# A change to a kernel

A Trainium2 kernel in raw Bass. Each change is traced through the code before it is run; then its result is given, and at the end why.

## The inputs

From the reference program:

~~~python
D_MODEL = 2048
BATCH = 1
SEQ = 256
DEPTH = 1
CHUNK = 64
PLE_DIM = 256
DN_HEADS = 16
DN_HEAD_DIM = 128
DN_WIDTH = DN_HEADS * DN_HEAD_DIM
SHORT_CONV = 4
CONV_CH = D_MODEL
CONV_KERNEL = 31
N_BRANCHES = 2
EPS = 1e-6
IN_SIZES = (3 * DN_WIDTH,
            DN_WIDTH,
            DN_HEADS,
            DN_HEADS,
            2 * CONV_CH,
            CONV_CH,
            N_BRANCHES * D_MODEL)
IN_COLS = sum(IN_SIZES)
N_HEADS = 16
QK_NOPE_DIM = 128
ROPE_DIM = 64
V_HEAD_DIM = 128
Q_LORA_RANK = 512
KV_LORA_RANK = 512
MLA_WIDTH = N_HEADS * V_HEAD_DIM
CONV_WIDTH = D_MODEL
CONV_K = 3
ROPE_THETA = 10000.0
RMS_EPS = 1e-6
BLOCK_Q = 128
IN_SPLIT = [
    Q_LORA_RANK,
    KV_LORA_RANK,
    ROPE_DIM,
    MLA_WIDTH,
    CONV_WIDTH,
    CONV_WIDTH,
    CONV_WIDTH,
    CONV_WIDTH,
    D_MODEL,
    D_MODEL,
]
IN_TOTAL = sum(IN_SPLIT)
_drawn_inputs = setup_inputs
def setup_inputs(seed=0):
    out = dict(first_inputs(seed))
    for name, value in second_inputs(seed + 1).items():
        if name != "x":
            out[name + "_2"] = value
    return out
def setup_inputs(seed=0):
    import zlib
    import numpy as np
    out = dict(_drawn_inputs(seed))
    spreads = {}
    factors = {'b_gate': 8.0,
     'b_dw': 2.892,
     'ln_b': 6.536,
     'pre_norm_g_2': 2.822,
     'q_a_norm_g_2': 8.0,
     'kv_a_norm_g_2': 8.0,
     'post_norm_g_2': 5.432}
    for name, (base, spread) in spreads.items():
        noise = np.random.default_rng([zlib.crc32(name.encode()), seed]).standard_normal(out[name].shape)
        drawn = base * np.exp(spread * noise) if base else spread * noise
        out[name] = __import__('jax').numpy.asarray(drawn.astype(out[name].dtype))
    for name, factor in factors.items():
        out[name] = (out[name] * factor).astype(out[name].dtype)
    return out
~~~

## The kernel

This version passes the check below. Parts that the changes do not touch are left out, as marked.

~~~python
from contextlib import ExitStack
import concourse.bass as bass
from concourse import mybir
ALU = mybir.AluOpType
ACT = mybir.ActivationFunctionType
AX = mybir.AxisListType
F32 = mybir.dt.float32
F32R = mybir.dt.float32r
I32 = mybir.dt.int32
P = 128
TOK = 256
TT = TOK // P
D = 2048
KT = D // P
# ... lines 15 to 27 left out
HEADS, DK = 16, 128
SEQ_CHUNK = 64
GH = 4
TURNS = [h for m in range(GH // 2) for h in (m, m + GH // 2)]
TAPS = 31
LEVELS = 5
NCH = TOK // SEQ_CHUNK
SCAN = 2 * (NCH - 1)
CHUNK_ROWS = [slice(c * SEQ_CHUNK, (c + 1) * SEQ_CHUNK) for c in range(TOK // 2 // SEQ_CHUNK)]
EARLY, LATE = slice(0, SEQ_CHUNK // 2), slice(SEQ_CHUNK // 2, SEQ_CHUNK)
BLK = SEQ_CHUNK // 2
BLOCKS = [slice(b * BLK, (b + 1) * BLK) for b in range(P // BLK)]
# ... lines 40 to 91 left out
OUT_SQ = 16
# ... lines 93 to 116 left out
def plan():
# ... lines 118 to 142 left out
    for name, iters, chunks, blocks in order:
        phases[name] = Phase(k, len(halves), b, iters, chunks, blocks)
        for _ in range(iters):
            for n, size in chunks:
                halves += [(k, x, size) for x in range(n)]
                k += 1
            b += blocks
    return phases, halves
# ... lines 151 to 156 stand in the diff
    return 2 * ((j + (base == OP_X1)) % 2)
class Chain:
    def __init__(self, eng, sem):
        self.eng, self.sem, self.n = eng, sem, 0
    def inc(self, ins):
        ins.then_inc(self.sem, 1)
        self.n += 1
    def wait(self, lag=0):
        if self.n > lag:
            self.eng.wait_ge(self.sem, self.n - lag)
    def link(self, ins):
        self.inc(ins)
        self.wait()
    def step(self):
        self.eng.sem_inc(self.sem, 1)
        self.n += 1
        self.wait()
# ... lines 174 to 178 left out
def build_layer(nc, t, out):
# ... lines 180 to 182 left out
    def sem(name):
        if name not in sems:
            sems[name] = ctx.enter_context(nc.semaphore(name))
        return sems[name]
# ... lines 187 to 208 left out
    with ctx:
# ... lines 210 to 212 left out
        same = sb("same", [P, P])
# ... lines 214 to 216 left out
        m1u = sb("m1u", [P, SEQ_CHUNK])
        tri_c, ident_c = sb("tri_c", [P, SEQ_CHUNK]), sb("ident_c", [P, SEQ_CHUNK])
# ... lines 219 to 243 left out
        with ExitStack() as st:
# ... lines 245 to 275 left out
            rows = s1("rows", [P, TOK])
            rdiag = s1("rdiag", [P, TT, P])
        with ExitStack() as st:
# ... lines 279 to 283 left out
            kT, us = s1("kT", [P, GH, TOK]), s1("us", [P, TT, GH, DK])
            ktok, qT = s1("ktok", [P, TT, GH, DK]), s1("qT", [P, GH, TOK])
            kbe, ke = s1("kbe", [P, TT, GH, DK]), s1("ke", [P, TT, GH, DK])
            vb = s1("vb", [P, TT, GH, DK])
            sz = s1("sz", [P, TT, GH, DK])
            wq4 = s1("wq4", [P, 3, GH, SHORT])
            dcol = s1("dcol", [P, 13, TT, GH])
# ... lines 291 to 295 left out
            decT, xs, bf, uinv, tinv = [s1(n, [P, TT, GH, SEQ_CHUNK]) for n in ("decT", "xs", "bf", "uinv", "tinv")]
            qkT = s1("qkT", [P, TT, GH, SEQ_CHUNK])
            state = s1("state", [P, GH, DK])
# ... lines 299 to 358 left out
        X = ctx.enter_context(nc.psum_tensor("aux", [P, 4, NB], F32))
# ... lines 360 to 362 left out
        def used(ph, hl, i=0):
# ... lines 364 to 368 left out
        def _(sp):
            def load(ph, cl, src, i=0, shape=None):
# ... lines 371 to 378 left out
                sp.dma_start(dst, src).then_inc(landed[k % RAW], 16)
# ... lines 380 to 383 left out
            def rows(src):
                return src.rearrange("r (k c) -> (r k) c", c=P)
            def place(r, n):
                slot, at = divmod(r * KT, P)
# ... lines 388 to 397 left out
            sp.dma_start(place(R_GPRE, 1), rows(t["g_pre"])).then_inc(sem("gpre_landed"), 16)
# ... lines 399 to 404 left out
            for r, name in ((R_LNG, "ln_g"), (R_LNB, "ln_b")):
                sp.dma_start(place(r, 1), rows(t[name])).then_inc(sem("rows_landed"), 16)
            sp.dma_start(place(R_GPRE2, 1), rows(t["pre_norm_g_2"].rearrange("(a n) -> a n", a=1))).then_inc(sem("rows_landed"), 16)
            sp.dma_start(place(R_CW2, TAPS2), rows(t["conv_w_2"])).then_inc(sem("rows_landed"), 16)
# ... lines 409 to 411 left out
            sp.dma_start(place(R_BDW, 1), rows(t["b_dw"])).then_inc(sem("rows_landed"), 16)
# ... lines 413 to 468 left out
        def _(pool):
# ... lines 470 to 530 left out
            c.wait()
# ... lines 532 to 534 left out
            c.wait()
            pool.sem_inc(sem("mask_ready"), 1)
            def read_quarters(land, src, landed):
                for q in range(P // TURN):
                    pool.dma_start(land[q * TURN:(q + 1) * TURN].rearrange("p (m c) -> p m c", c=P),
                                   src[:, q * P:(q + 1) * P].rearrange("(m t) c -> t m c", t=TURN)).then_inc(landed, 16)
            def turn(src, land, n):
                pool.dma_start(tok(turn_dram), src).then_inc(sem("turn_out"), 16)
# ... lines 543 to 597 left out
            def columns_k(i, first):
                heads = bass.ds(i * GH, GH)
                if not first:
                    pool.wait_ge(sem("scan_ready"), i * SCAN)
# ... lines 602 to 630 left out
            def reload(src, dst, ph, i, q):
                pool.wait_ge(w_used, used(ph, ph.hn - 7 + 2 * q, i))
                for n, r in enumerate(dst):
                    pool.dma_start(r[:, CT * q:CT * (q + 1), :].rearrange("p a b -> p (a b)"), src[n, q]).then_inc(sem(f"operand_landed{q}"), 16)
# ... lines 635 to 672 left out
            def load_gate(kind, j, n):
                src = gate_dram[kind, bass.ds(j, 1)].rearrange("a p n -> p (a n)")
                pool.dma_start(gth[n].rearrange("p t n -> p (t n)"), src).then_inc(sem(f"tile_landed{n}"), 16)
            pool.wait_ge(sem("gate_out"), 16 * 2 * NJ)
            pool.wait_ge(sem("qk_done"), NJ)
            load_gate(1, 0, 0)
            pool.wait_ge(sem("k_scaled"), NJ)
# ... lines 680 to 769 left out
        def _(act):
            c = Chain(act, sem("act_order"))
            A = nc.scalar.activation
            def split(h, i=0, hn=0, kn=0):
# ... lines 774 to 781 left out
                nc.scalar.copy(w_hi[:, h % HL, 0:n], raw[:, k % RAW, x * HALF:x * HALF + n]).then_inc(hi_ready, 1)
            def ahead(ph, hl, i=0):
                split(ph.h0 + hl + LEAD, i, ph.hn, ph.kn)
            def sig(ins, name, value):
                ins.then_inc(sem(name), 1)
                act.wait_ge(sem(name), value)
# ... lines 788 to 791 left out
            def stationary_hi(dst, kt, bank, scale_col, tr_sem, tr_value, hi_sem, hi_value):
                act.wait_ge(tr_sem, tr_value)
                c.inc(A(dst[:, kt], X[:, bank, 0:TOK], ACT.Copy, scale=scale_col[0]))
                sig(A(dst[:, kt + 1], X[:, bank, TOK:2 * TOK], ACT.Copy, scale=scale_col[1]), hi_sem, hi_value)
# ... lines 796 to 904 left out
            def z_block(j):
# ... lines 906 to 910 left out
                c.wait()
# ... lines 912 to 914 left out
            def z_steps(hl):
                if at_block(hl, 0) is not None:
                    z_block(at_block(hl, 0))
            for hl in range(ph.hn):
                ahead(ph, hl)
                z_steps(hl)
                if hl == LN_MEAN + 1:
                    act.wait_ge(sem("small_done"), SMALL_SUM)
                    sig(nc.scalar.copy(rows[:], X[:, 0, 0:TOK]), "rows_ready", 1)
                if hl == LN_MEAN + 2:
                    act.wait_ge(sem("small_done"), SMALL_MEAN)
                    sig(A(rows[:], X[:, 1, 0:TOK], ACT.Copy, scale=1.0 / PARTS), "rows_ready", 2)
            def z_steps_end(hl):
                z_steps(PH["ZB"].hn + hl)
            def own(ph, hl, i, first):
                for n, (evac, _, pad, (_, conv_end), silu, back) in enumerate(OWN_FIRST if first else OWN):
                    if hl == back + 1 and n < 2:
                        act.wait_ge(sem("tok_tr"), i * 2 + (n + 1))
                        if n:
                            if not first:
                                act.wait_ge(sem("k_scaled"), i)
                            for x in range(TT):
                                c.inc(nc.scalar.copy(ktok[:, x].rearrange("p h d -> p (h d)"), X[:, 2 + x]))
# ... lines 938 to 942 left out
                        sig(ins, "tok_ready", i * 2 + (n + 1))
                        c.wait()
                for n, (evac, _, pad, (_, conv_end), silu, back) in enumerate(OWN_FIRST if first else OWN):
# ... lines 946 to 953 left out
                    if hl == pad and first:
# ... lines 955 to 957 left out
                        c.inc(nc.scalar.copy(cpad[:, 0:2, SHORT - 1:], X[:, b].rearrange("p (a b) -> p a b", a=2)))
                        sig(nc.scalar.copy(cpad[:, 2:4, SHORT - 1:], X[:, b + 1].rearrange("p (a b) -> p a b", a=2)),
# ... lines 960 to 966 left out
            def first_taps(hl):
                for n, (_, _, _, (conv, _), _, _) in enumerate(OWN_FIRST):
# ... lines 969 to 981 left out
            def delta(hl, dv):
                if hl == 2:
                    act.wait_ge(sem("decay_done"), dv(1, 1))
                    sig(A(decT[:].rearrange("p t h i -> p (t h i)"), X[:, 0], ACT.Exp), "decT_ready", dv(1, 1))
# ... lines 986 to 989 left out
                if hl in (12, 14):
# ... lines 991 to 993 left out
                    for h in range(GH):
                        ins = A(vb[:, x, h], X[:, 1, h * DK:(h + 1) * DK], ACT.Copy, scale=dcol[:, 6, x, h:h + 1])
# ... lines 996 to 998 left out
                if hl == 13:
                    act.wait_ge(sem("uinv_ready"), dv(LEVELS, LEVELS))
                    for b, at in zip(BLOCKS, IN_CHUNK):
                        ins = nc.scalar.copy(uinv[b].rearrange("p t h i -> p (t h) i")[:, :, at], uinv_b[b])
                        if b is not BLOCKS[-1]:
                            c.inc(ins)
                    sig(ins, "u_diag", dv(1, 1))
                if hl == 16:
                    for x in range(TT):
                        act.wait_ge(sem("uw_done"), dv(4, x + 1))
                        sig(nc.scalar.copy(us[:, x].rearrange("p h d -> p (h d)"), X[:, x]), "u_ready", dv(2, x + 1))
                    for n, r in enumerate(CHUNK_ROWS):
                        act.wait_ge(sem("uw_done"), dv(4, TT + n + 1))
                        sig(nc.scalar.copy(wT[:, :, :, r].rearrange("p t h i -> p (t h) i"), X[:, 2 + n].rearrange("p (m i) -> p m i", i=SEQ_CHUNK)),
                            "w_ready", dv(2, n + 1))
                if hl in (18, 20, 22, 24):
                    n = (hl - 18) // 2
                    x, (rows, out_rows) = n // 2, scan_rows(n)
                    act.wait_ge(sem("o_done"), dv(4, n + 1))
                    for h in (0, GH // 2):
                        ins = nc.scalar.copy(otok[rows, x, h:h + GH // 2].rearrange("p h d -> p (h d)"), X[out_rows[h], 1, h * DK:(h + GH // 2) * DK])
# ... lines 1020 to 1022 left out
                    c.wait()
                if hl == 25:
                    sig(A(osq[:].rearrange("p t h d -> p (t h d)"), otok[:].rearrange("p t h d -> p (t h d)"), ACT.Square), "o_sq", dv(2, 1))
                if hl == 27:
                    act.wait_ge(sem("o_rstd"), dv(1, 1))
                    for x in range(TT):
                        for h in range(GH):
                            ins = A(otok[:, x, h], otok[:, x, h], ACT.Copy, scale=dcol[:, 10, x, h:h + 1])
# ... lines 1031 to 1057 left out
            for hl in range(ph.hn):
# ... lines 1059 to 1066 left out
                if hl == 2:
                    act.wait_ge(sem("ln_sq_used"), NJ)
                    sig(nc.scalar.copy(lnt[:, 0], X[:, 0, 0:TOK]), "ln_sq", NJ + 1)
                if hl == 5:
                    act.wait_ge(sem("small_done"), SMALL_RSTD)
                    sig(nc.scalar.copy(rows[:], X[:, 1, 0:TOK]), "rows_ready", 3)
                if hl in LN_HI:
# ... lines 1074 to 1077 left out
                    sig(nc.scalar.copy(luh[:].rearrange("p a b -> p (a b)"), y[:, CT * q:CT * (q + 1)].rearrange("p a b -> p (a b)")), "ln_hi", q + 1)
# ... lines 1079 to 1084 left out
            with act.Fori(1, NJ) as i:
                dv = lambda per, n: i * per + (n - per)
                for hl in range(ph.hn):
                    ahead(ph, hl, i)
                    delta(hl, dv)
# ... lines 1090 to 1094 left out
            for hl in range(ph.hn):
                ahead(ph, hl)
                delta(hl, dv)
# ... lines 1098 to 1109 left out
            for hl in range(ph.hn):
                ahead(ph, hl)
                if at_block(hl, 7) is not None and hl < ph.hn - 1:
# ... lines 1113 to 1122 left out
            sig(nc.scalar.copy(pTh[:].rearrange("p a b -> p (a b)"), X[:, 2]), "p_hi", 1)
# ... lines 1124 to 1127 left out
            for hl in range(ph.hn):
# ... lines 1129 to 1132 left out
                if at_block(hl, 0) is not None:
# ... lines 1134 to 1145 left out
            def projected(n):
# ... lines 1147 to 1149 left out
                c.wait()
                for x in range(TT):
                    nc.scalar.copy(e[:, x, 2 * n * NB:(2 * n + 1) * NB], acc[:, n, x]).then_inc(acc_free[n], 1)
# ... lines 1153 to 1234 left out
            def heads_evac(dst, bl, i, n=NB):
                act.wait_ge(w_used, used(ph, 2 * bl + 1, i))
                for x in range(TT):
                    nc.scalar.copy(dst(x), acc[:, bl % 2, x, 0:n]).then_inc(acc_free[bl % 2], 1)
# ... lines 1239 to 1325 left out
        def _(dve):
# ... lines 1327 to 1329 left out
            def sig(ins, name, value):
                ins.then_inc(sem(name), 1)
                dve.wait_ge(sem(name), value)
# ... lines 1333 to 1341 left out
            def over(ap, n):
                return ap.unsqueeze(2).to_broadcast([P, ap.shape[1], n])
            def rep(ap, n):
                return ap.unsqueeze(1).to_broadcast([P, n, ap.shape[1]])
            th = lambda tile: tile[:].rearrange("p t h d -> p (t h) d")
            col = lambda k: dcol[:, k].rearrange("p t h -> p (t h)")
# ... lines 1348 to 1354 left out
            chunks = lambda b: X[:, b].rearrange("p (m d) -> p m d", d=SEQ_CHUNK)
            blocks = lambda b: X[:, b, 0:TC2 * BLK].rearrange("p (m d) -> p m d", d=BLK)
            def gated(dst, tanh, s, done, free):
                dve.wait_ge(w_used, done)
                for x in range(TT):
                    V.scalar_tensor_tensor(dst(x), tanh(x), 1.0, acc[:, s, x], ALU.add, ALU.mult).then_inc(acc_free[s], 1)
# ... lines 1361 to 1363 left out
            c.wait()
# ... lines 1365 to 1420 left out
            def decays_in():
# ... lines 1422 to 1427 left out
                c.wait()
# ... lines 1429 to 1458 left out
            def gate_bias(kind, ph, bl, i, value):
                dve.wait_ge(sem("bias_landed"), 32 * value)
                dve.wait_ge(w_used, used(ph, 8 * bl + 7, i))
                for x in range(TT):
                    V.scalar_tensor_tensor((gtA, gtB)[kind][:, x], acc[:, kind, x], rstd(x), bgt[:, kind, :], ALU.mult, ALU.add).then_inc(acc_free[kind], 1)
            def tap(k, cur, src, w, out):
                c.wait(tap.apart - 1)
# ... lines 1466 to 1480 left out
            sig(V.tensor_tensor(stat[:, 0:2], stat[:, 40:42], stat[:, 42:44], ALU.add), "square_ready", SQ_X)
# ... lines 1482 to 1498 left out
            with dve.Fori(0, ph.iters) as i:
# ... lines 1500 to 1512 left out
                c.wait()
# ... lines 1514 to 1538 left out
            row4 = rep(rows[:], CT)
# ... lines 1540 to 1548 left out
            for hl in range(ph.hn):
                ahead(ph, hl)
                if at_block(hl, 1) is not None:
                    z_gate(at_block(hl, 1))
                if at_block(hl, 7) is not None:
                    gate_turned(at_block(hl, 7))
                conv_steps(steps, 16 + hl, 4, 44)
                if 16 + hl == 44:
                    c.wait()
# ... lines 1558 to 1562 left out
            def short_conv(hl, n, conv, conv_end, value, tap0):
# ... lines 1564 to 1568 left out
                for k, h in steps[len(steps) * (hl - conv) // m:len(steps) * (hl - conv + 1) // m]:
                    c.wait(GH - 1)
# ... lines 1571 to 1573 left out
                    else:
                        c.inc(V.scalar_tensor_tensor(cy[:, h], win, w, cy[:, h], ALU.mult, ALU.add))
                if hl == conv_end:
                    c.wait()
                    dve.sem_inc(sem("conv4_done"), 1)
            def own(ph, hl, i, tap0=0):
# ... lines 1580 to 1586 left out
                for n, (_, _, pad, (conv, conv_end), silu, back) in enumerate(OWN_FIRST if tap0 else OWN):
# ... lines 1588 to 1592 left out
                    if hl == silu and n < 2:
                        dve.wait_ge(sem("cth_ready"), i * 3 + (n + 1))
                        sig(V.scalar_tensor_tensor(flat((qT, kT)[n]), flat(cth), 1.0, flat(cy), ALU.add, ALU.mult), "s_ready", i * 2 + (n + 1))
                    if hl == back + 2 and n < 2:
                        dve.wait_ge(sem("tok_ready"), i * 2 + (n + 1))
                        sig(V.tensor_reduce(col(8 + n), cy[:].rearrange("p a n -> p (a n)").rearrange("p (m d) -> p m d", d=DK), AX.X, ALU.add),
                            "qk_square", i * 2 + (n + 1))
                if hl == 31:
                    dve.wait_ge(sem("decay_cols"), i + 1)
                    sig(V.tensor_tensor(th(gm), rep(tri_c[:], TC2), over(col(7), SEQ_CHUNK), ALU.mult), "gm_ready", i + 1)
            def z_silu(ph, i):
                dve.wait_ge(sem("tanh_ready"), i + (TANH_Z + 1))
                gated(lambda x: sz[:, x].rearrange("p h d -> p (h d)"), lambda x: sz[:, x].rearrange("p h d -> p (h d)"), 1, used(ph, 31, i), freed(ph, 3, i))
            def delta(hl, dv):
                if hl == 2:
# ... lines 1608 to 1614 stand in the diff
                    dve.wait_ge(sem("decT_ready"), dv(1, 1))
                    c.link(V.tensor_tensor(th(decT), th(decT), over(col(1), SEQ_CHUNK), ALU.mult))
                    sig(V.tensor_tensor(th(bf), chunks(2), th(decT), ALU.mult), "bf_ready", dv(1, 1))
                    c.link(V.tensor_tensor(th(xs), th(bf), rep(m1u[:], TC2), ALU.mult))
                    c.link(V.tensor_tensor(uinv_b, rep(ident_b[:], TC2), th(xs)[:, :, EARLY], ALU.subtract))
                    sig(V.tensor_tensor(uinv_b, uinv_b, th(xs)[:, :, LATE], ALU.subtract), "uinv_ready", dv(LEVELS, 1))
                    sig(V.transpose(tinv_b.rearrange("p m i -> p (m i)"), uinv_b.rearrange("p m i -> p (m i)")), "tinv_ready", dv(1, 1))
                for l in range(LEVELS):
# ... lines 1623 to 1629 left out
                    if hl == 7 + 2 * l:
# ... lines 1631 to 1633 left out
                        if l == LEVELS - 1:
                            for b in BLOCKS[::2]:
                                ins = V.tensor_scalar(th(uinv)[b, :, LATE], blocks(0)[b], -1.0, None, ALU.mult)
                                if b is BLOCKS[0]:
# ... lines 1638 to 1640 left out
                        sig(ins, "inv_ready", dv(LEVELS, l + 1))
                        if l < LEVELS - 1:
                            sig(V.transpose(uinv_b.rearrange("p m i -> p (m i)"), tinv_b.rearrange("p m i -> p (m i)")), "uinv_ready", dv(LEVELS, l + 2))
                        c.wait()
# ... lines 1645 to 1651 stand in the diff
                if V_CONV[0] <= hl <= V_CONV[1]:
                    short_conv(hl, 2, *V_CONV, dv(3, 3), 0)
                def v_silu(x):
                    dve.wait_ge(sem("cth_ready"), dv(3, 3))
                    at = slice(x * P, (x + 1) * P)
                    v = flat(cth).rearrange("p (h n) -> p h n", h=GH)[:, :, at]
                    sig(V.scalar_tensor_tensor(v, v, 1.0, cy[:, :, at], ALU.add, ALU.mult), "v_ready", dv(2, x + 1))
                if hl in (10, 11):
                    v_silu(hl - 10)
                for n in range(NCH):
                    x, (rows, out_rows) = n // 2, scan_rows(n)
# ... lines 1663 to 1669 stand in the diff
                        sig(ins, "scan_ready", dv(SCAN, 2 * n))
                        c.wait()
# ... lines 1672 to 1682 stand in the diff
                            c.wait()
                if hl == 25:
                    dve.wait_ge(sem("o_sq"), dv(2, 1))
                    sig(V.tensor_reduce(col(11), th(osq), AX.X, ALU.add), "o_square", dv(1, 1))
                if hl == 28:
                    dve.wait_ge(sem("o_sq"), dv(2, 2))
                    sig(V.tensor_tensor(th(otok), th(otok), th(sz), ALU.mult), "o_gated", dv(1, 1))
# ... lines 1690 to 1698 left out
            for hl in range(ph.hn):
# ... lines 1700 to 1712 left out
                if hl == 4:
# ... lines 1714 to 1716 left out
                    c.wait()
# ... lines 1718 to 1720 left out
                if hl in LN_SILU:
                    q = LN_SILU.index(hl)
                    dve.wait_ge(sem("ln_value"), 2 * CT * (q + 1))
                    sig(V.scalar_tensor_tensor(q4(y, q), lnt[:], 1.0, lnsq[:], ALU.add, ALU.mult), "ln_silu", q + 1)
# ... lines 1725 to 1733 left out
            c.link(V.memset(uinv[:], 0.0))
            c.restart()
            with dve.Fori(1, NJ) as i:
                dv = lambda per, n: i * per + (n - per)
                for hl in range(ph.hn):
                    ahead(ph, hl, i)
                    delta(hl, dv)
# ... lines 1741 to 1750 left out
            for hl in range(ph.hn):
                ahead(ph, hl)
                delta(hl, dv)
# ... lines 1754 to 1756 left out
            def merge(j):
# ... lines 1758 to 1760 left out
                sig(V.tensor_tensor(mtmp, mtmp, gy[:, :, j * NB:(j + 1) * NB], ALU.add), "m_ready", OP_M + j + 1)
            def merged_lo(hi, lo, j, base):
                for q in range(2):
                    dve.wait_ge(sem("m_hi"), 2 * (base + j) + q + 1)
                    kt = slice(CT * j + 2 * q, CT * j + 2 * q + 2)
                    sig(V.scalar_tensor_tensor(lo[:, kt], X[:, q].rearrange("p (a b) -> p a b", a=2), 0.5,
                                               hi[:, kt].bitcast(F32), ALU.mult, ALU.subtract), "m_lo", 2 * (base + j) + q + 1)
            def turned_lo(hi, lo, tile, j, base):
                for q in range(2):
                    dve.wait_ge(sem("m_hi"), 2 * (base + j) + q + 1)
                    kt = slice(CT * j + 2 * q, CT * j + 2 * q + 2)
# ... lines 1772 to 1776 left out
            for hl in range(ph.hn):
                ahead(ph, hl)
                if at_block(hl, 0) is not None:
                    merge(at_block(hl, 0))
                if at_block(hl, 7) is not None and hl < ph.hn - 1:
                    merged_turned(mtmpT, m_land, TURNS_YA, at_block(hl, 7), 0)
                if at_block(hl, 9) is not None:
# ... lines 1784 to 1788 left out
            def mix_gain(j):
                js = slice(j * NB, (j + 1) * NB)
# ... lines 1791 to 1793 left out
            for hl in range(ph.hn):
# ... lines 1795 to 1804 left out
                if at_block(hl, 1) is not None:
# ... lines 1806 to 1808 left out
            sig(V.tensor_reduce(stat[:, 4:6], squares(16), AX.X, ALU.add), "square_ready", SQ_MIX)
# ... lines 1810 to 1814 left out
            def residual(j):
                js = slice(j * NB, (j + 1) * NB)
                dve.wait_ge(sem(f"tile_landed{j % 2}"), 64 + 16 * (j // 2 + 1))
                c.inc(V.scalar_tensor_tensor(mix[:, 0, js], mix[:, 0, js], stat[:, 6:7], xres[:, j % 2, 0], ALU.mult, ALU.add))
# ... lines 1819 to 1831 left out
            def ple(j):
                js = slice(j * NB, (j + 1) * NB)
                dve.wait_ge(sem("tanh_ready"), TANH_PLE + j + 1)
                for x in range(TT):
                    V.scalar_tensor_tensor(e[:, x, js], pth[:, x], 1.0, e[:, x, js], ALU.add, ALU.mult).then_inc(acc_free[j % 2], 1)
# ... lines 1837 to 1855 left out
            def ple_last(x):
# ... lines 1857 to 1860 left out
                V.scalar_tensor_tensor(e[:, x, last], pth[:, x], 1.0, e[:, x, last], ALU.add, ALU.mult).then_inc(acc_free[1], 1)
# ... lines 1862 to 1965 left out
            for i in range(ph.iters):
                for hl in range(ph.hn):
# ... lines 1968 to 2011 left out
                    if hl in (30, 31):
                        steps = [(k, a) for k in range(TAPS2) for a in range(CT)]
                        for k, a in steps[6 * (hl - 30):6 * (hl - 29)]:
                            c.wait(CT - 1)
# ... lines 2016 to 2090 left out
            def last_gain(x):
                js = slice((NJ - 1) * NB, NJ * NB)
                at, total = OUT_SQ + NJ * x, stat[:, 60 + x:61 + x]
# ... lines 2094 to 2109 left out
        def _(pe):
            T = nc.tensor
            r1, r2 = (r1h, r1l), (r2h, r2l)
            def gemm(ph, hl, i, ops, kt0, bl, start, stop, n=NB, off=0, kts=2):
# ... lines 2114 to 2118 left out
                for k in range(kts):
                    at = slice(k * NB + off, k * NB + off + n)
# ... lines 2121 to 2129 left out
            def gemm_channels(ph, hl, i, ops, kt0, bl, start, stop):
# ... lines 2131 to 2135 left out
                for k in range(2):
                    for a in range(CT):
                        at = slice(k * NB + a * P, k * NB + (a + 1) * P)
# ... lines 2139 to 2142 left out
            def half_tile(ph, hl, x, ops):
# ... lines 2144 to 2149 left out
                for k in range(2):
                    at = slice(k * NB, (k + 1) * NB)
                    for m, (a, w) in enumerate(((ops[0], w_hi), (ops[0], w_lo), (ops[1], w_hi))):
                        ins = T.matmul(acc[:, s, x], a[:, 2 * q + k, x * P:(x + 1) * P], w[:, h % HL, at],
# ... lines 2154 to 2157 left out
            def narrow(ph, ops, n, bank):
                pe.wait_ge(lo_ready, LO_CREDIT + ph.h0 + 1)
                for kt in range(KT):
                    cols_ = slice(kt * n, (kt + 1) * n)
                    for m, (a, w) in enumerate(((ops[0], w_hi), (ops[0], w_lo), (ops[1], w_hi))):
                        ins = T.matmul(X[0:n, bank, 0:TOK], w[:, ph.h0 % HL, cols_], a[:, kt, :],
                                       start=kt == 0 and m == 0, stop=kt == KT - 1 and m == 2)
                ins.then_inc(w_used, 1)
            def narrow_tr(src, n, bank):
                for x in range(TT):
                    ins = T.transpose(X[:, bank, x * n:(x + 1) * n], src[0:n, x * P:(x + 1) * P], ident[0:n, 0:n])
                return ins
            def channels_first(src, bank):
                for a in range(CT):
                    for x in range(TT):
                        ins = T.transpose(X[:, bank + a // 2, (a % 2) * TOK + x * P:(a % 2) * TOK + (x + 1) * P],
                                          src(x, a), ident[:])
# ... lines 2175 to 2180 left out
            at = R_GPRE * KT % P
            T.transpose(X[:, 3, 0:KT], crow[at:at + KT, SLOT_GAINS], ident[at:at + KT, at:at + KT]).then_inc(sem("rows_tr"), 1)
# ... lines 2183 to 2201 left out
            def log_decays():
                pe.wait_ge(sem("mask_ready"), MASK_TRI)
                pe.wait_ge(sem("prep_ready"), PREP_GLOG)
                for x in range(TT):
                    T.matmul(X[:, 3, 64 + x * HEADS:64 + (x + 1) * HEADS], tri_incl[:], glog[:, x], start=True, stop=True)
                    T.matmul(X[:, 3, 96 + x * HEADS:96 + (x + 1) * HEADS], same[:], glog[:, x], start=True, stop=True)
                    for n in range(2):
                        at = 128 + (2 * x + n) * HEADS
                        ins = T.matmul(X[:, 3, at:at + HEADS], half_ones[:, n, :], glog[:, x], start=True, stop=True)
# ... lines 2211 to 2258 left out
            def part_sums(tile, kt):
                r = CHUNK_ROWS[kt % 2]
                return T.matmul(X[r, 0, 0:TOK], ones_mean[:, 0:SEQ_CHUNK], tile, start=kt < 2, stop=kt >= KT - 2)
            for hl in range(ph.hn):
# ... lines 2263 to 2268 left out
                if hl == LN_MEAN + 1:
                    pe.wait_ge(sem("rows_ready"), 1)
                    T.matmul(X[:, 1, 0:TOK], ones_mean[:], rows[:], start=True, stop=True).then_inc(sem("small_done"), 1)
            ph = PH["QKVZ"]
            def own(ph, hl, i):
                for n, (_, to_channels, _, _, _, back) in enumerate(OWN if i else OWN_FIRST):
# ... lines 2275 to 2277 left out
                    if hl == back and n < 2:
                        pe.wait_ge(sem("s_ready"), i * 2 + (n + 1))
                        for x in range(TT):
                            for h in range(GH):
# ... lines 2282 to 2291 stand in the diff
                    for b in range(len(BLOCKS)):
                        ins = T.matmul(X[BLOCKS[b], bank, m * BLK:(m + 1) * BLK], lhsT(m, b), rhs(m, b), start=True, stop=True)
                return ins
            def across(lhsT, rhs, src, dst):
                for m in range(len(PAIRS)):
                    for b in range(0, len(BLOCKS), 2):
                        ins = T.matmul(X[BLOCKS[b + dst], 0, m * BLK:(m + 1) * BLK], lhsT(m, b + src), rhs(m, b + src), start=True, stop=True)
# ... lines 2299 to 2301 left out
            def within(m, b):
                x, h = PAIRS[m]
                return bf[BLOCKS[b], x, h, IN_CHUNK[b]]
            def above(m, b):
                x, h = PAIRS[m]
                return bf[BLOCKS[b], x, h, LATE]
            def rows_of(tile):
# ... lines 2309 to 2315 stand in the diff
                if hl == 1:
                    if dv(2, 0):
                        pe.wait_ge(sem("oT_hi"), dv(2, 0))
# ... lines 2319 to 2325 stand in the diff
                            pe.wait_ge(sem("tinv_ready"), dv(1, 1))
                        else:
                            pe.wait_ge(sem("inv_ready"), dv(LEVELS, l))
                        if l < LEVELS - 1:
                            ins = per_block(0, within, block_of(tinv_b))
# ... lines 2331 to 2341 left out
                if hl in (11, 13):
                    x = (hl - 11) // 2
                    pe.wait_ge(sem("qkT_ready"), dv(1, 1))
# ... lines 2345 to 2347 left out
                    for h in range(GH):
                        at = h * TOK + x * P
                        ins = T.transpose(X[:, 1, h * DK:(h + 1) * DK], cth[:].rearrange("p a b -> p (a b)")[:, at:at + P], ident[:])
                    ins.then_inc(sem("v_tr"), 1)
                if hl == 15:
                    pe.wait_ge(sem("vb_ready"), dv(2, 2))
                    pe.wait_ge(sem("inv_ready"), dv(LEVELS, LEVELS))
# ... lines 2355 to 2362 stand in the diff
                        for n, r in enumerate(CHUNK_ROWS):
                            ins = T.matmul(X[:, 2 + n, m * SEQ_CHUNK:(m + 1) * SEQ_CHUNK], kbe[r, x, h], uinv[r, x, h], start=True, stop=True)
                            if (x, h) == PAIRS[-1]:
                                ins.then_inc(sem("uw_done"), 1)
                for n in range(NCH):
                    x, (rows, out_rows) = n // 2, scan_rows(n)
                    hs = [slice(h * DK, (h + 1) * DK) for h in range(GH)]
                    if hl == 16 + 2 * n and n:
                        pe.wait_ge(sem("scan_ready"), dv(SCAN, 2 * n - 1))
                        for h in TURNS:
                            ins = T.matmul(X[out_rows[h], 0, hs[h]], wT[:, x, h, rows], state[:, h], start=True, stop=True)
                        ins.then_inc(sem("scan_done"), 1)
                    if hl == 17 + 2 * n:
                        if n == 0:
                            pe.wait_ge(sem("u_ready"), dv(2, 2))
                            pe.wait_ge(sem("w_ready"), dv(2, 2))
                            pe.wait_ge(sem("qdT_ready"), dv(1, 1))
                        else:
                            pe.wait_ge(sem("scan_ready"), dv(SCAN, 2 * n))
                            pe.wait_ge(sem("o_ready"), dv(NCH, n))
# ... lines 2383 to 2394 stand in the diff
                    channels_first(lambda x, a: otok[:, x, a], 0).then_inc(sem("oT_tr"), 1)
            for hl in range(ph.hn):
                model_half(ph, hl, 0, r1)
                if hl < 2:
                    for q, tile in ((2 * hl, lnsq), (2 * hl + 1, lnt)):
# ... lines 2400 to 2414 left out
            for i in range(1, NJ):
                dv = lambda per, n: (i - 1) * per + n
                for hl in range(ph.hn):
                    model_half(ph, hl, i, r1)
                    if hl == 9:
                        pe.wait_ge(sem("inv_ready"), dv(LEVELS, 2))
                    if hl == 16:
                        pe.wait_ge(sem("u_ready"), dv(2, 2))
                        pe.wait_ge(sem("w_ready"), dv(2, 2))
# ... lines 2424 to 2430 stand in the diff
                if hl < 8:
                    pe.wait_ge(sem(f"operand_landed{hl // 2}"), 32)
                model_half(ph, hl, 0, r1)
                delta(hl, dv)
# ... lines 2435 to 2465 left out
            for hl in range(ph.hn):
# ... lines 2467 to 2470 left out
                for s, dst in ((1, lambda x: X[:, op_bank(OP_X1, n) + x]), (0, lambda x: acc[:, n, x])):
                    for x in range(TT):
                        for m, (a, w) in enumerate(((pTh, w_hi), (pTh, w_lo), (pTl, w_hi))):
# ... lines 2474 to 2533 left out
            for i in range(ph.iters):
                for hl in range(ph.hn):
# ... lines 2536 to 2554 left out
                    if hl == 11:
                        pe.wait_ge(acc_free[0], freed(ph, 2, i))
                        pe.wait_ge(sem("qrT_ready"), i + 1)
                        tiles = ((0, P, slice(0, P)), (1, TOK, slice(P, SCORES)))
                        for h in range(GH):
                            for x, keys, at in tiles:
                                T.matmul(X[:, h, at], qTn[:, h, x * P:(x + 1) * P], kTn[:, h, 0:keys], start=x == 0, stop=False)
                        for a in range(GH // 2):
                            for x, keys, at in tiles:
                                for h in (2 * a, 2 * a + 1):
                                    r = slice(h % 2 * ROPE, (h % 2 + 1) * ROPE)
                                    ins = T.matmul(X[:, h, at], qrT[r, a, x * P:(x + 1) * P], krT[r, 0:keys], start=False, stop=x == TT - 1)
# ... lines 2567 to 2630 left out
        for at in range(first, first + blocks * NB, NB):
# ... lines 2632 to 2645 left out
~~~

## The check

Each version is built for the chip and then run in the instruction-level simulator with its race detector on. The run must end, and the outputs must be finite and agree with the reference within bounds. A version can fail by a data race, a semaphore race, a deadlock, NaN or inf, wrong values, a read of memory that it has not written, or a refusal by the build. The simulator fills memory that was never written with NaN and refuses most reads of bytes that still belong to an earlier tile.

## Change 1, to the kernel above

~~~diff
--- before.py
+++ after.py
@@ -151,6 +151,10 @@
 def scan_rows(n):
     rows, other = CHUNK_ROWS[n % 2], CHUNK_ROWS[1 - n % 2]
     return rows, [rows if h < GH // 2 else other for h in range(GH)]
+PLACES = [(slice(0, 2 * SEQ_CHUNK), slice(0, 2 * SEQ_CHUNK), slice(0, GH // 2)),
+          (slice(0, SEQ_CHUNK), slice(SEQ_CHUNK, 2 * SEQ_CHUNK), slice(GH // 2, GH)),
+          (slice(SEQ_CHUNK, 2 * SEQ_CHUNK), slice(0, SEQ_CHUNK), slice(GH // 2, GH))]
+STATE_BANK = [0 if h < GH // 2 else 2 for h in range(GH)]
 def at_block(hl, lag):
     return (hl - lag) // 8 - 1 if hl >= 8 + lag and (hl - lag) % 8 == 0 else None
 def op_bank(base, j):
@@ -1608,7 +1612,12 @@
                     dve.wait_ge(sem("cols_ready"), dv(1, 1))
                     c.inc(V.tensor_tensor(th(kbe), th(ktok), over(col(4), DK), ALU.mult))
                 if hl == 2:
-                    sig(V.tensor_tensor(th(ke), th(ktok), over(col(5), DK), ALU.mult), "k_scaled", dv(1, 1))
+                    for dst, src, hs in PLACES:
+                        by = dcol[src, 5, :, hs].unsqueeze(3).to_broadcast([src.stop - src.start, TT, GH // 2, DK])
+                        ins = V.tensor_tensor(ke[dst, :, hs], ktok[src, :, hs], by, ALU.mult)
+                        if src is not PLACES[-1][1]:
+                            c.inc(ins)
+                    sig(ins, "k_scaled", dv(1, 1))
                     c.wait()
                 if hl == 3:
                     dve.wait_ge(sem("B_done"), dv(1, 1))
@@ -1645,7 +1654,12 @@
                 if hl == 9:
                     dve.wait_ge(sem("qk_done"), dv(1, 1))
                     c.link(V.tensor_tensor(th(decT), th(decT), rep(tri_c[:], TC2), ALU.mult))
-                    sig(V.tensor_tensor(th(qkT), chunks(1), th(decT), ALU.mult), "qkT_ready", dv(1, 1))
+                    scores = X[:, 1].rearrange("p (t h i) -> p t h i", t=TT, h=GH)
+                    for dst, src, hs in PLACES:
+                        ins = V.tensor_tensor(qkT[dst, :, hs], scores[dst, :, hs], decT[src, :, hs], ALU.mult)
+                        if src is not PLACES[-1][1]:
+                            c.inc(ins)
+                    sig(ins, "qkT_ready", dv(1, 1))
                 if hl == 15:
                     dve.wait_ge(sem("egc_landed"), dv(32, 32))
                     sig(V.tensor_tensor(flat(qdT), flat(qT), flat(egc_rep), ALU.mult), "qdT_ready", dv(1, 1))
@@ -1663,7 +1677,7 @@
                     if hl == 17 + 2 * n and n:
                         dve.wait_ge(sem("scan_done"), dv(SCAN, 2 * n))
                         for h in (0, GH // 2):
-                            v = us[rows, x, h:h + GH // 2].rearrange("p h d -> p (h d)")
+                            v = us[out_rows[h], x, h:h + GH // 2].rearrange("p h d -> p (h d)")
                             ins = V.tensor_tensor(v, v, X[out_rows[h], 0, h * DK:(h + GH // 2) * DK], ALU.subtract)
                             if h == 0:
                                 c.inc(ins)
@@ -1672,11 +1686,11 @@
                     if hl == 18 + 2 * n and n < NCH - 1:
                         dve.wait_ge(sem("scan_done"), dv(SCAN, 2 * n + 1))
                         if n == 0:
-                            sig(V.tensor_copy(state[:].rearrange("p h d -> p (h d)"), X[:, 0]), "scan_ready", dv(SCAN, 1))
+                            sig(V.tensor_copy(state[:].rearrange("p (b h) d -> p b (h d)", b=2), X[:, 0:3:2, 0:GH // 2 * DK]), "scan_ready", dv(SCAN, 1))
                         else:
                             for h in range(GH):
                                 ins = V.scalar_tensor_tensor(state[:, h], state[:, h], degl[:, x, n % 2, h:h + 1],
-                                                             X[:, 0, h * DK:(h + 1) * DK], ALU.mult, ALU.add)
+                                                             X[:, STATE_BANK[h], h % (GH // 2) * DK:(h % (GH // 2) + 1) * DK], ALU.mult, ALU.add)
                                 if h < GH - 1:
                                     c.inc(ins)
                             sig(ins, "scan_ready", dv(SCAN, 2 * n + 1))
@@ -2282,10 +2296,11 @@
                                 ins = T.transpose(X[:, 2 + x, h * DK:(h + 1) * DK], (qT, kT)[n][:, h, x * P:(x + 1) * P], ident[:])
                         ins.then_inc(sem("tok_tr"), 1)
             PAIRS = [(x, h) for x in range(TT) for h in range(GH)]
-            def per_chunk(bank, lhsT, rhs):
+            def per_chunk(bank, lhsT, rhs, placed=False):
                 for m, (x, h) in enumerate(PAIRS):
-                    for r in CHUNK_ROWS:
-                        ins = T.matmul(X[r, bank, m * SEQ_CHUNK:(m + 1) * SEQ_CHUNK], lhsT(x, h, r), rhs(x, h, r), start=True, stop=True)
+                    for n, r in enumerate(CHUNK_ROWS):
+                        to = scan_rows(n)[1][h] if placed else r
+                        ins = T.matmul(X[to, bank, m * SEQ_CHUNK:(m + 1) * SEQ_CHUNK], lhsT(x, h, r), rhs(x, h, r), start=True, stop=True)
                 return ins
             def per_block(bank, lhsT, rhs):
                 for m in range(len(PAIRS)):
@@ -2309,7 +2324,7 @@
                 return lambda x, h, r: tile[r, x, h]
             def columns_of(tile):
                 return lambda x, h, r: tile[:, h, x * P + r.start:x * P + r.stop]
-            def delta(hl, dv, i=None):
+            def delta(hl, dv, own_tr=0):
                 if hl == 0:
                     pe.wait_ge(sem("tok_ready"), dv(2, 2))
                     per_chunk(2, columns_of(kT), columns_of(kT)).then_inc(sem("B_done"), 1)
@@ -2319,7 +2334,7 @@
                         pe.wait_ge(sem("oT_lo"), dv(2, 0))
                     pe.wait_ge(sem("gm_ready"), dv(1, 1))
                     T.matmul(X[:, 0], strict_lo[:], gm[:].rearrange("p t h i -> p (t h i)"), start=True, stop=True).then_inc(sem("decay_done"), 1)
-                    per_chunk(1, columns_of(kT), columns_of(qT)).then_inc(sem("qk_done"), 1)
+                    per_chunk(1, columns_of(kT), columns_of(qT), True).then_inc(sem("qk_done"), 1)
                 for l in range(LEVELS):
                     if hl == 5 + 2 * l:
                         if l == 0:
@@ -2355,8 +2370,8 @@
                     pe.wait_ge(sem("u_diag"), dv(1, 1))
                     pe.wait_ge(sem("k_scaled"), dv(1, 1))
                     for x, h in PAIRS:
-                        for r in CHUNK_ROWS:
-                            ins = T.matmul(X[r, x, h * P:(h + 1) * P], uinv[r, x, h], vb[r, x, h], start=True, stop=True)
+                        for n, r in enumerate(CHUNK_ROWS):
+                            ins = T.matmul(X[scan_rows(n)[1][h], x, h * P:(h + 1) * P], uinv[r, x, h], vb[r, x, h], start=True, stop=True)
                         if h == GH - 1:
                             ins.then_inc(sem("uw_done"), 1)
                     for m, (x, h) in enumerate(PAIRS):
@@ -2383,12 +2398,14 @@
                             for h in TURNS:
                                 T.matmul(X[out_rows[h], 1, hs[h]], qdT[:, h, x * P + rows.start:x * P + rows.stop], state[:, h], start=h % (GH // 2) == 0, stop=False)
                         for h in TURNS:
-                            ins = T.matmul(X[out_rows[h], 1, hs[h]], qkT[rows, x, h], us[rows, x, h],
+                            ins = T.matmul(X[out_rows[h], 1, hs[h]], qkT[out_rows[h], x, h], us[out_rows[h], x, h],
                                            start=n == 0 and h % (GH // 2) == 0, stop=(h + 1) % (GH // 2) == 0)
                         ins.then_inc(sem("o_done"), 1)
                         if n < NCH - 1:
-                            for h in range(GH):
-                                ins = T.matmul(X[:, 0, hs[h]], ke[rows, x, h], us[rows, x, h], start=True, stop=True)
+                            if n == 0 and own_tr:
+                                pe.wait_ge(sem("tok_ready"), own_tr)
+                            for h in TURNS:
+                                ins = T.matmul(X[:, STATE_BANK[h], hs[h % (GH // 2)]], ke[out_rows[h], x, h], us[out_rows[h], x, h], start=True, stop=True)
                             ins.then_inc(sem("scan_done"), 1)
                 if hl == 29:
                     pe.wait_ge(sem("o_gated"), dv(1, 1))
@@ -2424,7 +2441,7 @@
                     if hl == 25:
                         pe.wait_ge(sem("o_ready"), dv(NCH, NCH))
                     own(ph, hl, i)
-                    delta(hl, dv, i)
+                    delta(hl, dv, 2 * i + 1)
             ph = PH["YB"]
             dv = lambda per, n: (NJ - 1) * per + n
             for hl in range(ph.hn):
~~~

### Trace

1. The hunks, in order.
- H1: adds `PLACES` (dst rows, src rows, heads): (0:128, 0:128, h0-1), (0:64, 64:128, h2-3), (64:128, 0:64, h2-3). `STATE_BANK` = [0,0,2,2].
- H2: DVE writes `ke` in three instructions, heads 2-3 with halves swapped; `k_scaled` goes on the last.
- H3: `qkT` in three instructions, from `scores[dst]` (X bank 1) and `decT[src]`; `qkT_ready` goes on the last.
- H4: the scan subtract uses `us[out_rows[h]]`.
- H5: the state copy reads X banks 0 and 2, columns 0:256; the update reads `STATE_BANK[h]`.
- H6: `per_chunk` gains `placed`.
- H7: PE `delta` takes `own_tr`.
- H8: the qk matmuls are placed in bank 1.
- H9: the u matmuls are placed in banks x.
- H10: o and state matmuls read at `out_rows[h]`; state goes to banks 0 and 2 in `TURNS` order; a new wait on `tok_ready`.
- H11: the loop passes `2 * i + 1`.

2. Do the layouts agree? Let A = 0:64 and B = 64:128. `scan_rows(0)` gives rows A and out_rows [A,A,B,B]; `scan_rows(1)` gives rows B and [B,B,A,A]. For head 2, chunk 0, H8 puts the scores on B. H3's third place writes `qkT[B]` from `scores[B]` times `decT[A]`, and A holds chunk 0's decay. H2's third place writes `ke[B]` from `ktok[A]` with `dcol[A,5]`. H9 puts u for chunk 0 on B, and ACT copies `X[:, x]` whole into `us`, so `us[B]` holds chunk 0. H10 reads `qkT`, `ke` and `us` at `out_rows[2]` = B. H4 subtracts `X[out_rows[h], 0]` from `us[out_rows[h]]`. For global n = 2, 3, `scan_rows` uses n % 2, the same placement. The layouts agree for all four chunks.

3. Signal counts. `src is not PLACES[-1][1]` compares slice objects. The three src slices are distinct objects, so the first two instructions take `c.inc` and the third takes `sig`. `k_scaled` and `qkT_ready` still rise by one per trip. H2 is followed by `c.wait()`, which covers the first two `ke` writes. In H3 no `c.wait()` is printed directly after, but `sig` waits on the third instruction of the in-order DVE queue, and the chain waits again in later steps before PE reads `qkT` at hl 17.

4. Operand legality on DVE. H2: both SBUF inputs, `ktok[src]` and `dcol[src]`, start on the same partition; only the output moves. H3: one PSUM input and one SBUF input. The Trainium skill ("VectorE: DVE Perf Modes") confines both the hang and the back end's refusal to SBUF inputs that start apart, which neither case has. H4's SBUF input and output now start where its PSUM input starts. H5's `X[:, 0:3:2, 0:256]` steps two banks along the partition, shape [128,2,256], matching `p b (h d)` with b=2. All legal.

5. PE operands. H8: K=128, M=64, output at partition 0 or 64. H9: `uinv[r]` and `vb[r]` share a start, output at `scan_rows(n)[1][h]`. H10: `lhsT` and `rhs` both start at `out_rows[h]`. Starts are 0 or 64 throughout.

6. Row tiles in one bank. The Trainium skill ("PSUM — Partial Sum Buffer") reports a collision when TensorE writes from different row tiles of one tiling mode meet in one bank and quadrant; it also quotes the vendor in the wider form of one bank.
- State matmuls at n=0, `TURNS` = [0,2,1,3]: h0 row tile 0 to bank 0, h2 row tile 64 to bank 2, h1 row tile 0 to bank 0, h3 row tile 64 to bank 2. Each bank sees one row tile. Between n and n+1 stand `scan_done` and `scan_ready`.
- o matmuls, bank 1: h0 row tile 0 to partitions A, h2 row tile 64 to B. Quadrants are disjoint.
- u matmuls, bank x, in issue order:
  - h0: (row 0 → A), (row 64 → B)
  - h1: the same
  - h2: (row 0 → B), (row 64 → A)
  - h3: the same

7. The boundary h1 to h2 in H9. The second matmul of h1 is `T.matmul(X[B, x, 128:256], uinv[B,x,1], vb[B,x,1])`, row tile 64. The next instruction is `T.matmul(X[B, x, 256:384], uinv[A,x,2], vb[A,x,2])`, row tile 0. Both write bank x, partitions 64:128, quadrants 2 and 3, 128 columns each. No wait stands between them: the loop holds only matmuls, and `then_inc(uw_done)` comes at h == 3. Matmuls of different row groups overlap in the array, starting a few ns apart; ending in order does not keep their writes apart. Likewise h1's first matmul (row 0 → A) and h2's second (row 64 → A) are three instructions apart. Before the change, the u matmuls of row tile r always wrote partitions r, so they brought only one row tile to each quadrant of these banks. Disjoint columns do not help, since the unit is bank by quadrant. This is a PSUM conflict that nothing orders, for x=0 and x=1, on every trip, at hl 15 of the first `delta`.

8. Bank 2 as the new state bank. Its users in `delta`, in the printed lines: B scores (hl 0, read by DVE at hl 3), then w (PE hl 15, ACT hl 16). PE waits `w_ready` dv(2,2) at hl 17, n=0, before the state write, which closes that reader. `own` transposes q into banks 2+x and k later. On trip i=1 the new wait is `tok_ready` ≥ 3, which is ACT's value `i*2 + 1` for q. That closes q's reader if q's `back` lies before 17.

9. The k transpose into bank 2 against DVE's last state read at hl 22 (n=2). PE waits `scan_ready` dv(6,5) at hl 22 inside `delta`, after `own` of the same hl. k's `back` in `OWN` is left out, so this cannot be settled. The same holds for a possible deadlock on the new `tok_ready` wait, which needs q's `back` ≤ 17.

10. Accumulation bits. State matmuls use `start=True, stop=True`, so nothing accumulates. In bank 1 the o groups keep their flags: h0 and h2 start on disjoint quadrants, and h1 and h3 overwrite on cleared bits. Columns 0:256 of banks 0 and 2 are written on all 128 partitions before DVE reads them, so no unwritten bytes are read. In the last pass `own_tr` is 0 and no `own` is printed in that loop.

11. Weighing. Values, shapes and counts hold (steps 2 to 5, 10). Steps 8 and 9 leave possible hazards that depend on unseen constants and arise at hl 17 or later. Step 7 is visible in the printed lines, occurs on every trip and comes earlier, at hl 15. The forecast is a PSUM bank conflict between the u matmuls of heads 1 and 2, reported as a data race.

Verdict before the run: it fails with a data race (chance of passing: 36 in 100).

### Result

The version failed with a data race.

~~~text
PsumBankConflict: PSUM bank conflict (core 0): PE WRITE(aux) and the earlier PE WRITE(aux) both use PSUM bank 4, partitions 64-95, and nothing orders them: the earlier instruction is PE instruction #3036 and engine PE is only synchronized with PE instructions through #3020. PSUM collision: two Tensor Engine matmuls from different row tiles (stationary operands at SBUF partitions 64 and 0, tiling mode 64x64) write the same PSUM bank quadrant (partitions 64-127 and 64-127) without ordering. The PE array runs different row tiles of one tiling mode concurrently; on trn2 this is NRT error 1004 (PSUM_COLLISION) at 4 or more fp32 columns per matmul and silently wrong sums at 1-2 columns.
Prior Instruction I-11265 :  PE Matmult out=[dt.float32@aux_set+131200:[[2048, 64], [1, 128]]] in=[dt.float32@vb_set+65664:[[1024, 64], [1, 128]], dt.float32@uinv_set+32832:[[512, 64], [1, 64]]] start_tensor_calc=True stop_tensor_calc=True tile_size=(64, 64) tile_position=(64, 64) 
Current Instruction I-11266 :  PE Matmult out=[dt.float32@aux_set+131328:[[2048, 64], [1, 128]]] in=[dt.float32@vb_set+256:[[1024, 64], [1, 128]], dt.float32@uinv_set+128:[[512, 64], [1, 64]]] start_tensor_calc=True stop_tensor_calc=True tile_size=(64, 64) tile_position=(0, 64) 
~~~

## Trying a fix

Step 7 found it: I-11265 is head 1's `vb[B]` matmul (row tile 64), I-11266 head 2's `vb[A]` (row tile 0), same bank, partitions 64-127. With no wait between them, the u matmuls need one row tile per quadrant of a bank, so heads 0-1 get bank 0 and heads 2-3 bank 1; ACT's copy must follow.

~~~diff
--- before.py
+++ after.py
@@ -1011,5 +1011,6 @@
                     for x in range(TT):
                         act.wait_ge(sem("uw_done"), dv(4, x + 1))
-                        sig(nc.scalar.copy(us[:, x].rearrange("p h d -> p (h d)"), X[:, x]), "u_ready", dv(2, x + 1))
+                        hs = slice(x * (GH // 2), (x + 1) * (GH // 2))
+                        sig(nc.scalar.copy(us[:, :, hs].rearrange("p t h d -> p t (h d)"), X[:, x].rearrange("p (t n) -> p t n", t=TT)), "u_ready", dv(2, x + 1))
                     for n, r in enumerate(CHUNK_ROWS):
                         act.wait_ge(sem("uw_done"), dv(4, TT + n + 1))
@@ -2370,8 +2371,9 @@
                     pe.wait_ge(sem("u_diag"), dv(1, 1))
                     pe.wait_ge(sem("k_scaled"), dv(1, 1))
-                    for x, h in PAIRS:
+                    for h, x in [(h, x) for h in range(GH) for x in range(TT)]:
+                        at = (x * (GH // 2) + h % (GH // 2)) * P
                         for n, r in enumerate(CHUNK_ROWS):
-                            ins = T.matmul(X[scan_rows(n)[1][h], x, h * P:(h + 1) * P], uinv[r, x, h], vb[r, x, h], start=True, stop=True)
-                        if h == GH - 1:
+                            ins = T.matmul(X[scan_rows(n)[1][h], h // (GH // 2), at:at + P], uinv[r, x, h], vb[r, x, h], start=True, stop=True)
+                        if h % (GH // 2) == GH // 2 - 1 and x == TT - 1:
                             ins.then_inc(sem("uw_done"), 1)
                     for m, (x, h) in enumerate(PAIRS):
~~~

Bank 0 then takes row tile 0 on partitions 0:64 and row tile 64 on 64:128; bank 1 takes the reverse throughout. Four matrices of 128 columns fill each bank. `uw_done` still rises twice for u, after each complete bank, so ACT never reads a bank PE still fills. PE waits for both `u_ready` counts before using `us`. The remaining risk is bank 2 against `own`, whose `back` values are unseen; it was hidden behind this fault. Chance of passing: 77 in 100.

The patched version passed the check.

The patched version passed, so the simulator finds the u matmuls of the two head groups free of conflict and meets no deadlock or race on bank 2; it was not run on a chip. The patch cures the fault by placement, adds no wait and keeps the whole change. ACT can still start its first copy after half the u matmuls. A wait between the head groups would also separate them, at the price of that order.

## Why change 1 failed

The rule comes from the message and from the Trainium skill ("PSUM — Partial Sum Buffer"): writes from different row tiles of one tiling mode into one bank quadrant collide when nothing orders them, and disjoint columns do not help. Before the change the output was `X[r, x, ...]`, so the u matmuls brought only one row tile to each quadrant of a bank. By that page a chip would raise error 1004 at 128 columns (not run).

The trace in hindsight. The forecast of a failure by a PSUM bank conflict was right, and step 7 decided it. The second pair that step 7 names, on partitions 0:64, is not reported; the patched version's banks separate it too. Step 3's claim that the chain waits again before PE reads `qkT` is borne out by the printed `c.wait()` under `if hl == 7 + 2 * l` (hl 11, 13, 15). Steps 8 and 9 left bank 2 and the `tok_ready` wait open on the unseen `OWN`. The patched version keeps the state matmuls into `STATE_BANK` and that wait, and the simulator met neither a deadlock nor a race there; where q's and k's `back` lie is still not printed.

To carry over. When a change moves the output of a matmul on 64 or fewer rows to other partitions than its operands, list for each PSUM bank and quadrant the row tiles that write it in issue order. Two row tiles of one tiling mode in one bank quadrant with no wait between them can collide, even at disjoint columns.
